# A change to a kernel

A Trainium2 kernel in raw Bass. Each change is traced through the code before it is run; then its result is given, and at the end why.

## The inputs

From the reference program:

~~~python
D_MODEL = 1024
BATCH = 1
SEQ = 512
DEPTH = 2
POOL_GROUPS = 4
POOL_WINDOWS = (2, 4, 8, 16)
POOL_WIDTH = 3 * D_MODEL // 8
POOL_GROUP_DIM = POOL_WIDTH // POOL_GROUPS
CONV_WIDTH = 3 * D_MODEL // 8
HEAD_DIM = 64
DIL_CONFIGS = ((128, 1), (512, 4), (2048, 16))
HEADS_PER_GROUP = 4
ATTN_HEADS = HEADS_PER_GROUP * len(DIL_CONFIGS)
ATTN_WIDTH = ATTN_HEADS * HEAD_DIM
ATTN_OUT_WIDTH = HEADS_PER_GROUP * HEAD_DIM
ROT_DIM = HEAD_DIM // 4
ROPE_THETA = 500000.0
QUERY_BLOCK = 128
N_BRANCHES = 3
IN_SPLITS = (POOL_WIDTH, CONV_WIDTH, CONV_WIDTH, CONV_WIDTH, ATTN_WIDTH, ATTN_WIDTH, ATTN_WIDTH, N_BRANCHES * D_MODEL)
IN_WIDTH = POOL_WIDTH + 3 * CONV_WIDTH + 3 * ATTN_WIDTH + N_BRANCHES * D_MODEL
MEM_LEN = 256
MEM_HEADS = 4
MEM_HEAD_DIM = D_MODEL // 8
MEM_WIDTH = MEM_HEADS * MEM_HEAD_DIM
D_FF = ((8 * D_MODEL // 3 + 127) // 128) * 128
CONV_K = 3
RMS_EPS = 1e-6
GRID_W = 64
CTX_LEN = 256
ROPE_THETA_2 = 10000.0
ROPE_FREQS = HEAD_DIM // 4
A_HEADS = 8
def setup_inputs(seed=0):
    out = dict(first_inputs(seed))
    for name, value in second_inputs(seed + 1).items():
        if name != "x":
            out[name + "_2"] = value
    return out
def setup_inputs(seed=0):
    import zlib
    import numpy as np
    out = dict(_drawn_inputs(seed))
    spreads = {}
    factors = {'b_mod_2': 2.853,
     'norm_g_2': 4.641,
     'qk_norm_a_2': 8.0,
     'diff_lambda_2': 5.485,
     'diff_subln_2': 8.0,
     'sink_c_2': 8.0,
     'rpb_d_2': 8.0}
    for name, (base, spread) in spreads.items():
        noise = np.random.default_rng([zlib.crc32(name.encode()), seed]).standard_normal(out[name].shape)
        drawn = base * np.exp(spread * noise) if base else spread * noise
        out[name] = __import__('jax').numpy.asarray(drawn.astype(out[name].dtype))
    for name, factor in factors.items():
        out[name] = (out[name] * factor).astype(out[name].dtype)
    return out
~~~

## The kernel

This version passes the check below. Parts that the changes do not touch are left out, as marked.

~~~python
from contextlib import ExitStack, contextmanager
import concourse.bass as bass
from concourse import mybir
ALU = mybir.AluOpType
ACT = mybir.ActivationFunctionType
AX = mybir.AxisListType
F32 = mybir.dt.float32
F32R = mybir.dt.float32r
I32 = mybir.dt.int32
P = 128
DEPTH = 2
D = 1024
KB = D // P
T = 512
TC = 256
# ... lines 16 to 18 left out
POOL = 3
HEADS = 4
QKV = 6
MIX_IN = 4 * POOL + 3 * QKV
FF = 2816 // P
DOWN_UNITS = -(-FF // KB)
C_BX, C_BB, C_BC, C_Q, C_K, C_V = POOL, 2 * POOL, 3 * POOL, 4 * POOL, 4 * POOL + QKV, 4 * POOL + 2 * QKV
G_MIX, G_MIXP, G_MEM, G_MEMP, G_KV, G_FFN, G_FFNP = (KB * i for i in range(7))
C_SCALE = 7 * KB
C_CONVB = C_SCALE + POOL
C_CONVF = C_CONVB + 3 * POOL
NPAR = C_CONVF + 3 * FF
SPLIT_AHEAD = 2
# ... lines 32 to 39 left out
MOD_CHUNK = 6
MOD_LAYER = MOD_CHUNK * KB
# ... lines 42 to 48 left out
DR = 14
BW = DR * HD
# ... lines 51 to 56 stand in the diff
    def __init__(self, *names):
        self.n = {name: 0 for name in names}
        self.var = {name: 0 for name in names}
    def at(self, name, more=0):
        return self.n[name] + more + self.var[name]
    def add(self, name, k=1):
        self.n[name] += k
    @contextmanager
    def loop(self, eng, count, **per):
        n0, v0 = dict(self.n), dict(self.var)
        with eng.Fori(0, count) as i:
            for name, k in per.items():
                self.var[name] = i * k + self.var[name]
            yield i
        for name in self.n:
            moved = self.n[name] - n0[name]
            assert moved == per.get(name, 0), (name, moved, per)
            self.n[name] = n0[name] + count * moved
            self.var[name] = v0[name]
def build(nc, stream, modw, crow, x, mem, params1, positions, consts, poolw, masks, ctx, params2, small2, rope2, band, rpb, out):
    with ExitStack() as stack:
        def sem(name):
            return stack.enter_context(nc.semaphore(name))
        top = [0]
        def place(name, shape, dt=F32, at=None):
            size = 1
            for s in shape[1:]:
                size *= s
            if at is None:
                at = top[0]
                top[0] += -(-size // 8) * 8
            return nc.alloc_sbuf_tensor_at(name, shape, dt, offset=base0 + 4 * at)
        base0 = -(-nc.sbuf_base // 32) * 32
        RAW = place("RAW", [P, RAW_SLOTS, D])
# ... lines 91 to 93 left out
        ONES = place("ONES", [P, P])
        COL = place("COL", [P, 16])
        at_par = top[0]
        PAR = place("PAR", [P, DEPTH, NPAR])
        PL = place("PL", [P, NPAR])
# ... lines 99 to 106 left out
        X = place("X", [P, KB, T])
        S0 = top[0]
        SCR_N = 4608
# ... lines 110 to 112 left out
        RS = place("RS", [P, TA], at=S0 + 3 * TA)
        TMP = place("TMP", [P, 2, TA], at=S0 + 4 * TA)
        Z = top[0]
        HHI = place("HHI", [P, KB, T], F32R, at=Z)
        HLO = place("HLO", [P, KB, T], F32R, at=Z + KB * T)
        HVAL = place("HVAL", [P, KB, T], at=Z + KB * T)
        Y = place("Y", [P, KB, T], at=Z)
        ZU = Z + 2 * KB * T
        U = place("U", [P, MIX_IN, T], at=ZU)
        ZB = ZU + MIX_IN * T
        BHI = place("BHI", [P, KB, T], F32R, at=ZB)
        BLO = place("BLO", [P, KB, T], F32R, at=ZB + KB * T)
        ZT = ZB + 2 * KB * T
# ... lines 126 to 129 left out
        CROW = [place(f"CROW{v}", [P, D], at=at) for v, at in enumerate((ZT - D, ZT + 3 * T + 8 + 2 * P))]
        MODW = [place(f"MODW{s}", [P, D], at=S0 + SCR_N - (2 - s) * D) for s in range(2)]
        top1 = ZT + 3 * T + 8 + 2 * P + D
        PU = place("PU", [P, 5, T + 16], at=S0)
        CB = place("CB", [P, 2, T + 2], at=S0 + 5 * (T + 16))
# ... lines 135 to 151 left out
        KV = place("KV", [P, KB, TC], at=ZB)
        VM = place("VM", [P, 2, HEADS * P], at=ZB + KB * TC)
        QM = place("QM", [P, HEADS, T], at=ZB + KB * TC + 2 * HEADS * P)
# ... lines 155 to 157 left out
        FHI = place("FHI", [P, FF, T], F32R, at=ZU)
        FLO = place("FLO", [P, FF, T], F32R, at=ZU + FF * T)
# ... lines 160 to 166 stand in the diff
        at2 = [Z]
        def place2(name, shape, dt=F32):
# ... lines 169 to 213 left out
        FLAT = PS[:].rearrange("p b n -> p (b n)")
# ... lines 215 to 320 left out
        def skewed(half):
            row = HD * (2 * HD - 1)
            return bass.AP(tensor=bias_rows.tensor, offset=(1 - half) * row + HD - 1,
# ... lines 324 to 335 stand in the diff
        val_ready, hi_ready, lo_ready = sem("val_ready"), sem("hi_ready"), sem("lo_ready")
        pooled, pool_mixed = sem("pooled"), sem("pool_mixed")
        vt_done, vt_ready, roped = sem("vt_done"), sem("vt_ready"), sem("roped")
# ... lines 339 to 342 left out
        conv_ready, silu_ready = sem("conv_ready"), sem("silu_ready")
        rows_in, in2, ctx_in = sem("rows_in"), sem("in2"), sem("ctx_in")
        modw_in = [sem(f"modw_in{s}") for s in range(2)]
        crow_in, crow_ready, mod_used = sem("crow_in"), sem("crow_ready"), sem("mod_used")
# ... lines 347 to 349 left out
        sq_summed = sem("sq_summed")
# ... lines 351 to 365 left out
        kept_high, kept_low, first_low = sem("kept_high"), sem("kept_low"), sem("first_low")
# ... lines 367 to 373 stand in the diff
        @block.sync
# ... lines 375 to 385 stand in the diff
            sp.dma_start(MASK0[:], masks[:, 0:T + 3]).then_inc(consts_in, 16)
            sp.dma_start(MASK12[:], masks[:, T + 3:T + 3 + 2 * P]).then_inc(consts_in, 16)
            sp.dma_start(MEM[:], mem).then_inc(mem_in, 16)
            def stream_in(first, last):
                with sp.Fori(first, last) as i:
                    for s in range(RAW_SLOTS):
                        sp.wait_ge(split_ready, i * RAW_SLOTS + (s + 1 - RAW_SLOTS))
# ... lines 393 to 404 left out
        def _(pool):
            for l in range(DEPTH):
                before_up = (l + 1) * UNITS_1 - DOWN_UNITS * KB - 2 * FF
                if l:
                    pool.wait_ge(mod_used, l * MOD_LAYER)
                pool.wait_ge(units_done, before_up - 2 * HEADS - KB)
# ... lines 411 to 420 stand in the diff
            def grid_bias(j):
                pool.wait_ge(grid_in, 64 * (j + 1))
                for h in range(2):
                    b = GRID_BIAS[j % 2][h].rearrange("p (d c) -> p d c", c=HD)
                    nc.gpsimd.tensor_tensor(b, b, CMASK[:].unsqueeze(1).to_broadcast([P, DR, HD]), ALU.add).then_inc(grid_ready, 1)
# ... lines 426 to 484 left out
        def _(pe):
            m = Marks(*MARKS)
            def products(out, slot, b, hi, lo, start, stop):
                nc.tensor.matmul(out, WH[:, slot, b * P:(b + 1) * P], hi, start=start, stop=False)
                nc.tensor.matmul(out, WH[:, slot, b * P:(b + 1) * P], lo, start=False, stop=False)
                return nc.tensor.matmul(out, WL[:, slot, b * P:(b + 1) * P], hi, start=False, stop=stop)
            def unit_in():
                pe.wait_ge(split_ready, m.at("units", 1))
                return m.n["units"] % SLOTS
# ... lines 494 to 521 stand in the diff
                        last = products(bank(3 * slots[0]), slots[0], k, hi[:, k, :], lo[:, k, :], k == 0, k == KB - 1)
                        if k == KB - 1:
                            unit_out(last)
                    if k >= LAG:
                        last = products(bank(3 * slots[1]), slots[1], k - LAG, hi[:, k - LAG, :], lo[:, k - LAG, :], k == LAG, k == KB + LAG - 1)
                unit_out(last)
            def keep_clock(count):
                for _ in range(count):
                    nc.tensor.matmul(bank(5, P), ONES[:], IDENT[:], start=True, stop=True)
# ... lines 531 to 538 left out
            def sum_squares(n, clock=18):
                keep_clock(clock)
                for k in range(KB):
                    m.add("sq")
                    pe.wait_ge(sq_ready, m.at("sq"))
                    for c0 in range(0, n, T):
                        c1 = min(c0 + T, n)
                        last = nc.tensor.matmul(FLAT[:, 6 * T + c0:6 * T + c1], ONES[:], SQ[:, k % 2, c0:c1], start=k == 0, stop=k == KB - 1,
                                                skip_group_check=True)
                    last.then_inc(sq_summed, 1)
# ... lines 549 to 573 left out
            def memory_sums():
                for k in range(KB):
                    m.add("sq")
# ... lines 577 to 589 stand in the diff
                    m.add("pool", 16)
# ... lines 591 to 678 left out
                for q in range(3 * KB):
# ... lines 680 to 711 left out
                    first = q // 3 % 3
# ... lines 713 to 737 left out
                m.add("mem", KB)
# ... lines 739 to 748 stand in the diff
                        last = nc.tensor.transpose(PS[:, 4 + c, hh * P:(hh + 1) * P], KV[:, HEADS + hh, c * P:(c + 1) * P], IDENT[:])
                    last.then_inc(vt_done, 1)
                m.add("vtr", 2)
                pe.wait_ge(vt_ready, m.at("vtr"))
# ... lines 753 to 769 left out
                pe.wait_ge(lo_ready, m.at("lo"))
                for _ in range(HEADS):
                    slot = unit_in()
                    set_in(slot)
                    for b in range(KB):
                        last = products(bank(3 * slot + b // 4), slot, b, OMHI[:, b % 4, :], OMLO[:, b % 4, :], b % 4 == 0, b % 4 == 3)
# ... lines 776 to 783 stand in the diff
                m.add("lo", FF)
                pe.wait_ge(lo_ready, m.at("lo"))
                pe.sem_inc(passed, 1)
                with m.loop(pe, KB // 2, units=2 * DOWN_UNITS, use0=1, use1=1):
                    for p in range(2):
                        set_in(p)
                        for k in range(FF):
                            if k % KB == 0:
                                slot = unit_in()
                            last = products(bank(3 * p), slot, k % KB, FHI[:, k, :], FLO[:, k, :], k == 0, k == FF - 1)
# ... lines 794 to 801 stand in the diff
                parts = ((bank(3 * slot), slice(0, T)), (bank(3 * slot + 1, TC), slice(T, TA)))[:2 if full else 1]
                for k in range(KB):
                    if ready:
                        m.add("lo")
                        pe.wait_ge(lo_ready, m.at("lo"))
# ... lines 807 to 813 left out
            def chunk2_pair(hi, lo, fulls):
                slots = [(m.n["units"] + x) % SLOTS for x in range(2)]
# ... lines 816 to 1095 left out
        def _(act):
            m = Marks(*MARKS)
            A = nc.scalar.activation
            def unit_wait():
                m.add("units")
                act.wait_ge(units_done, m.at("units"))
                return (m.n["units"] - 1) % SLOTS
            def split_high():
                s, d = m.n["w"] % RAW_SLOTS, m.n["w"] % SLOTS
                m.add(f"lap{s}")
                m.add("w")
                act.wait_ge(landed[s], m.at(f"lap{s}") * 16)
                if m.n["w"] > SLOTS:
                    act.wait_ge(units_done, m.at("w", -SLOTS))
                A(WH[:, d, :], RAW[:, s, :], ACT.Copy).then_inc(high_split, 1)
            def take(dst, n=T):
                p = unit_wait()
                m.add(f"use{p}")
                A(dst, PS[:, 3 * p:3 * p + 1, 0:n], ACT.Copy).then_inc(taken[p], 1)
                split_high()
# ... lines 1116 to 1119 left out
            def squares(src, n, before=None):
                for k in range(KB):
                    if before is not None:
                        before(k)
                    dst = square_slot(k)
                    src(k, dst, n)
                m.add("sqt", KB - 1)
            def squares_summed(src, n):
                for k in range(KB):
                    if k >= 2:
                        act.wait_ge(sq_summed, m.at("sum", k - 1))
                    src(k, SQ[:, k % 2, :], n)
                m.add("sum", KB)
# ... lines 1133 to 1136 left out
            def root(n, dst=None, src=None, summed=False):
                if summed:
                    act.wait_ge(sq_summed, m.at("sum"))
                else:
                    m.add("stat")
                    act.wait_ge(stat_done, m.at("stat"))
                inverse_root(RS[:, 0:n] if dst is None else dst, FLAT[:, 6 * T:6 * T + n] if src is None else src).then_inc(root_ready, 1)
# ... lines 1144 to 1149 left out
            def of_x(k, dst, n):
                m.add("x")
                act.wait_ge(x_ready, m.at("x"))
                A(dst[:, 0:n], X[:, k, :], ACT.Square, scale=D ** -0.5).then_inc(sq_ready, 1)
            def high(dst, src, sem_=None):
# ... lines 1155 to 1162 stand in the diff
                def exps(n):
                    m.add("max")
# ... lines 1165 to 1168 left out
                for n in range(count):
                    if n + 1 < count:
                        exps(n + 1)
# ... lines 1172 to 1181 stand in the diff
                    A(MEM_SQ[:, k, :], MEM[:, k, :], ACT.Square, scale=D ** -0.5).then_inc(sq_ready, 1)
                m.add("sum", KB)
            def memory_root():
                act.wait_ge(sq_summed, m.at("sum"))
# ... lines 1186 to 1204 stand in the diff
                    A(RT[:], SIN[:], ACT.Sin, scale=0.5).then_inc(sin_ready, 1)
                    A(COS[:], SIN[:], ACT.Sin).then_inc(sin_ready, 1)
# ... lines 1207 to 1225 left out
                def gate(dst, bk):
# ... lines 1227 to 1287 left out
                    if i == 2:
                        unit_passed()
# ... lines 1290 to 1301 stand in the diff
                    A(VM[:, c, :], bank(4 + c), ACT.Copy).then_inc(vt_ready, 1)
                attention(16, 2, lambda n: FLAT[:, 2 * (n % 2) * T:2 * (n % 2) * T + TC], P ** -0.5, plain_probs)
                for hh in range(HEADS):
                    m.add("otd")
                    act.wait_ge(ot_done, m.at("otd"))
                    A(OMHI[:, hh, :], bank(hh), ACT.Copy).then_inc(hi_ready, 1)
                def of_mo(k, dst, n):
# ... lines 1309 to 1313 left out
                    sq = A(dst[:, 0:n], bank(3 * p + k % 2), ACT.Square, scale=D ** -0.5)
                    sq.then_inc(taken[p] if k % 2 else sq_ready, 1)
                    if k % 2:
                        split_high()
# ... lines 1318 to 1335 stand in the diff
                        unit_wait()
# ... lines 1337 to 1343 stand in the diff
                        if k < KB - 1 or part < DOWN_UNITS - 1:
                            split_high()
                    m.add(f"use{k % 2}")
                    A(Y[:, k, :], bank(3 * (k % 2)), ACT.Copy)
                    A(dst[:, 0:n], bank(3 * (k % 2)), ACT.Square, scale=D ** -0.5).then_inc(taken[k % 2], 1)
# ... lines 1349 to 1353 left out
                squares(of_down, T)
# ... lines 1355 to 1363 stand in the diff
            def spans(full):
                return ((0, slice(0, T)), (1, slice(T, TA)))[:2 if full else 1]
            def squares_x(full, ctx_first):
                for k in range(KB):
                    if k >= 2:
                        act.wait_ge(sq_summed, m.at("sum", k - 1))
# ... lines 1370 to 1593 left out
        def _(dve):
# ... lines 1595 to 1599 left out
            STT = nc.vector.scalar_tensor_tensor
            def split_low():
                s, d = m.n["w"] % RAW_SLOTS, m.n["w"] % SLOTS
                m.add(f"lap{s}")
                m.add("w")
                dve.wait_ge(high_split, m.at("w"))
                TT(WL[:, d, :], RAW[:, s, :], WH[:, d, :].bitcast(F32), ALU.subtract).then_inc(split_ready, 1)
            def par(c):
                return PL[:, c:c + 1]
# ... lines 1609 to 1621 left out
            def y_arrived(k):
                for j in ((0, 1) if k == 1 else (k,)):
                    m.add(f"use{j % 2}")
                for p in range(2) if k == 1 else (k % 2,):
                    dve.wait_ge(taken[p], m.at(f"use{p}", 1))
            def root_inverse(n):
                m.add("root")
                dve.wait_ge(root_ready, m.at("root"))
                dve.sem_inc(passed, 1)
            def low(dst, src, hi):
# ... lines 1632 to 1645 stand in the diff
                    dve.drain()
                    for b in (k, k + 1):
                        TT(X[:, b, :], X[:, b, :], Y[:, b, :], ALU.add).then_inc(x_ready, 1)
# ... lines 1649 to 1656 stand in the diff
                else:
                    m.add("sq", KB)
# ... lines 1659 to 1681 left out
            nc.vector.memset(MX[:], 0.0).then_inc(taken[0], 1)
            nc.vector.memset(DEN[:], 0.0).then_inc(taken[1], 1)
# ... lines 1684 to 1692 stand in the diff
                nc.vector.tensor_copy(POS, SIN[:].bitcast(I32))
# ... lines 1694 to 1700 left out
                for part in TURN_PARTS:
                    STT(ANG, TURN, -part, ANG, ALU.mult, ALU.add)
                    dve.drain()
                TS(SIN[:], ANG, PI_IN, -PI_IN, ALU.min, ALU.max).then_inc(ang_ready, 1)
                split_low()
                dve.wait_ge(sin_ready, 2)
                TS(SIN[:], COS[:], COL[:, 2:3], None, ALU.mult)
                TT(RT[:], RT[:], RT[:], ALU.mult)
                dve.drain()
                TS(COS[:], RT[:], -2.0, 1.0, ALU.mult, ALU.add)
                dve.drain()
# ... lines 1712 to 1720 stand in the diff
                def split_behind(c):
                    while m.n["w"] < first + SPLIT_AHEAD + c + 1:
                        split_low()
                dve.drain()
# ... lines 1725 to 1735 stand in the diff
                        TT(PU[:, w + 1, 16:], PU[:, w, 16:], PU[:, w, 16 - s:16 - s + T], ALU.add)
# ... lines 1737 to 1742 left out
                    for r, w in rows:
# ... lines 1744 to 1746 left out
                        dve.drain()
# ... lines 1748 to 1753 stand in the diff
                    TT(CB[:, 0, 2:], U[:, C_BC + c, :], U[:, C_BX + c, :], ALU.mult)
# ... lines 1755 to 1835 left out
                for i in range(KB):
# ... lines 1837 to 1845 left out
                    TT(MT[:, i % 2, :], MT[:, i % 2, :], PART[:, i, :], ALU.add).then_inc(merge_done, 1)
                    split_low()
                    m.add("hi")
                    dve.wait_ge(hi_ready, m.at("hi"))
                    STT(MLO[:, i, :], MT[:, i % 2, :], 0.5, MHI[:, i, :].bitcast(F32), ALU.mult, ALU.subtract).then_inc(lo_ready, 1)
                    if i == 2:
# ... lines 1852 to 1864 stand in the diff
                root_inverse(T)
# ... lines 1866 to 1878 stand in the diff
                m.add("units", HEADS)
# ... lines 1880 to 1885 left out
                def mo_arrived(k):
# ... lines 1887 to 1889 left out
                    if k % 2:
                        m.add(f"use{k // 2 % 2}")
                        dve.wait_ge(taken[k // 2 % 2], m.at(f"use{k // 2 % 2}", 1))
                    else:
                        m.add("sq")
                        dve.wait_ge(sq_ready, m.at("sq"))
                for k in range(KB):
                    add_squares(k, T, mo_arrived)
# ... lines 1898 to 1904 stand in the diff
                def modulation(u, v, s):
                    if v == 0:
                        m.add(f"modw{s}")
                        dve.wait_ge(modw_in[s], m.at(f"modw{s}") * 16)
                    dve.sem_inc(passed, 1)
                    TTR(MODW[s][:] if v else FLAT[:, 6 * T:6 * T + D], MODW[s][:], CROW[v][:], 1.0, 0.0, ALU.mult, ALU.add, MODT[:, s, v:v + 1])
# ... lines 1911 to 1938 stand in the diff
                for k in range(KB):
# ... lines 1940 to 1946 left out
                split_low()
# ... lines 1948 to 1954 stand in the diff
            dve.wait_ge(in2, 32)
# ... lines 1956 to 2212 left out
    units = []
# ... lines 2214 to 2246 left out
    stream = np.stack(units).reshape(len(units), P, D)
# ... lines 2248 to 2251 left out
    par = np.stack([np.concatenate([columns(a[n][l]) for n in (
        "norm_mix_pre", "norm_mix_post", "norm_mem_pre", "norm_mem_post", "norm_memkv", "norm_ffn_pre", "norm_ffn_post",
        "pool_scale", "conv_b_w", "conv_ffn_w")], axis=1) for l in range(DEPTH)], axis=1)
# ... lines 2255 to 2313 left out
~~~

## The check

Each version is built for the chip and then run in the instruction-level simulator with its race detector on. The run must end, and the outputs must be finite and agree with the reference within bounds. A version can fail by a data race, a semaphore race, a deadlock, NaN or inf, wrong values, a read of memory that it has not written, or a refusal by the build. The simulator fills memory that was never written with NaN and refuses most reads of bytes that still belong to an earlier tile.

## Change 1, to the kernel above

~~~diff
--- before.py
+++ after.py
@@ -51,6 +51,7 @@
 BIAS_HEADS = 2 * HEADS
 STAGED_AT = 13
 LAG = 4
+RAW_LAG = 2
 RAW_SLOTS = 4
 SLOTS = 2
 class Marks:
@@ -160,7 +161,9 @@
         FT = place("FT", [P, 1, T], at=S0)
         FC = place("FC", [P, 1, T], at=S0 + T)
         UA = place("UA", [P, 1, T + 8], at=S0 + 2 * T)
-        assert 3 * T + 8 <= SCR_N - 2 * D
+        SQ_RAW = place("SQ_RAW", [P, 3, T], at=S0)
+        RF = place("RF", [P, T], at=S0 + 3 * T + 16)
+        assert 4 * T + 16 <= SCR_N - 2 * D
         assert ZU + 2 * FF * T <= ZT - D and ZU + (C_Q + KB) * T + 2 * KB * TC <= ZB
         limit = (nc.sbuf_usable_end - base0) // 4
         assert top1 <= limit, (top1, limit)
@@ -324,12 +327,16 @@
                            ap=[[(DR + 1) * row, BIAS_HEADS], [2 * HD - 2, HD], [row, DR], [1, HD]])
         def bank(b, n=T):
             return PS[:, b, 0:n]
+        def mix_gain(l):
+            return lambda k: PAR[:, l, G_MIX + k:G_MIX + k + 1]
+        UP_TAKEN = (28, 81)
         landed = [sem(f"landed{s}") for s in range(RAW_SLOTS)]
         high_split, split_ready, units_done = sem("high_split"), sem("split_ready"), sem("units_done")
         ones_in, par_in, x_part = sem("ones_in"), sem("par_in"), [sem(f"x_part{j}") for j in range(4)]
         taken = [sem("taken0"), sem("taken1")]
         consts_in, mem_in, pool_in, stored = sem("consts_in"), sem("mem_in"), sem("pool_in"), sem("stored")
         passed = sem("passed")
+        raw_read, up_scaled, gate_scaled = sem("raw_read"), sem("up_scaled"), sem("gate_scaled")
         tables_ready, sin_ready, ang_ready = sem("tables_ready"), sem("sin_ready"), sem("ang_ready")
         x_ready, sq_ready, sq_taken = sem("x_ready"), sem("sq_ready"), sem("sq_taken")
         stat_done, root_ready = sem("stat_done"), sem("root_ready")
@@ -367,7 +374,7 @@
         grid_in, grid_ready = sem("grid_in"), sem("grid_ready")
         RAW_LAPS = tuple(f"lap{s}" for s in range(RAW_SLOTS))
         MARKS = ("sum", "of", "qkh", "qks", "vh", "vs", "r", "sc", "comb", "ptl", "modw0", "modw1", "crow", "modu", "relu", "y", "hsq", "bias", "in2", "units", "use0", "use1", "consts", "mem", "pool", "x", "sq", "sqt", "stat", "root", "val", "hi", "lo", "pooled", "mixed",
-                 "vt", "vtr", "roped", "s", "max", "exp", "pt", "pts", "o", "otk", "merge", "gate", "ab", "conv", "silu", "otd", "inverse", "sums", "w") + RAW_LAPS
+                 "vt", "vtr", "roped", "s", "max", "exp", "pt", "pts", "o", "otk", "merge", "gate", "ab", "conv", "silu", "otd", "inverse", "sums", "rawr", "ups", "gts", "w") + RAW_LAPS
         block = stack.enter_context(nc.Block())
         n_units = DEPTH * UNITS_1 + DEPTH * UNITS_2
         QUAD = {name: 1 for name in RAW_LAPS} | {"w": RAW_SLOTS}
@@ -375,11 +382,15 @@
         def _(sp):
             sp.dma_start(ONES[:], consts[:, P:2 * P]).then_inc(ones_in, 16)
             sp.dma_start(COL[:], consts[:, 2 * P:2 * P + 16]).then_inc(ones_in, 16)
+            sp.dma_start(PAR[:], params1).then_inc(par_in, 16)
+            def first_units(s0, s1):
+                for s in range(s0, s1):
+                    sp.dma_start(RAW[:, s, :], stream[s, :, :]).then_inc(landed[s], 16)
             for j in range(4):
                 sp.dma_start(X[:, 2 * j:2 * j + 2, :], x[:, 2 * j:2 * j + 2, :]).then_inc(x_part[j], 16)
-            sp.dma_start(PAR[:], params1).then_inc(par_in, 16)
-            for s in range(RAW_SLOTS):
-                sp.dma_start(RAW[:, s, :], stream[s, :, :]).then_inc(landed[s], 16)
+                if j == 1:
+                    first_units(0, SPLIT_AHEAD)
+            first_units(SPLIT_AHEAD, RAW_SLOTS)
             sp.dma_start(SIN[:].bitcast(I32), positions.partition_broadcast(P)).then_inc(consts_in, 16)
             sp.dma_start(IDENT[:], consts[:, 0:P]).then_inc(consts_in, 16)
             sp.dma_start(INV16[:].rearrange("p a b -> p (a b)"), consts[:, 2 * P + 16:2 * P + 64]).then_inc(consts_in, 16)
@@ -411,10 +422,21 @@
                 for v in range(2):
                     pool.dma_start(CROW[v][:], crow[v * D:(v + 1) * D].partition_broadcast(P)).then_inc(crow_in, 16)
                 pool.wait_ge(units_done, before_up + 1)
-                for u in range(MOD_LAYER):
+                def load_modulation(u):
                     if u >= 2:
                         pool.wait_ge(mod_used, l * MOD_LAYER + u - 1)
                     pool.dma_start(MODW[u % 2][:], modw[l * MOD_LAYER + u, :, :]).then_inc(modw_in[u % 2], 16)
+                load_modulation(0)
+                load_modulation(1)
+                for j in range(FF):
+                    pool.wait_ge(taken[0], UP_TAKEN[l] + j + 1)
+                    nc.gpsimd.tensor_tensor(UA[:, 0, 8:8 + T], UA[:, 0, 8:8 + T], RF[:], ALU.mult).then_inc(up_scaled, 1)
+                    if j:
+                        load_modulation(j + 1)
+                    pool.wait_ge(silu_ready, l * FF + j + 1)
+                    nc.gpsimd.tensor_tensor(FC[:, 0, :], FC[:, 0, :], RF[:], ALU.mult).then_inc(gate_scaled, 1)
+                for u in range(FF + 1, MOD_LAYER):
+                    load_modulation(u)
             def keep_low(dst, src, hi, n):
                 pool.wait_ge(kept_high, n)
                 nc.gpsimd.tensor_tensor(dst, src, hi.bitcast(F32), ALU.subtract).then_inc(kept_low, 1)
@@ -494,28 +516,55 @@
             def unit_out(last):
                 last.then_inc(units_done, 1)
                 m.add("units")
-            def set_in(p):
-                pe.wait_ge(taken[p], m.at(f"use{p}", 1))
+            def set_in(p, behind=0):
+                pe.wait_ge(taken[p], m.at(f"use{p}", 1 - behind))
                 m.add(f"use{p}")
             def sets_idle():
                 for p in range(2):
                     pe.wait_ge(taken[p], m.at(f"use{p}", 1))
-            def chunk(hi, lo, n=T, ready=False):
+            def chunk(hi, lo, n=T, ready=False, behind=0):
                 slot = unit_in()
-                set_in(slot)
+                set_in(slot, behind)
                 for k in range(KB):
                     if ready:
                         m.add("lo")
                         pe.wait_ge(lo_ready, m.at("lo"))
                     last = products(bank(3 * slot, n), slot, k, hi[:, k, 0:n], lo[:, k, 0:n], k == 0, k == KB - 1)
                 unit_out(last)
-            def chunk_pair(hi, lo):
+            def raw_pair(hi, lo, sums, more, release=False):
                 slots = [(m.n["units"] + x) % SLOTS for x in range(2)]
-                keep_clock(16)
+                keep_clock(18)
                 pe.wait_ge(split_ready, m.at("units", 2))
                 for slot in slots:
                     set_in(slot)
+                for k in range(KB + RAW_LAG):
+                    if k < KB:
+                        if sums:
+                            m.add("sq")
+                            pe.wait_ge(sq_ready, m.at("sq"))
+                            nc.tensor.matmul(FLAT[:, 6 * T:7 * T], ONES[:], SQ_RAW[:, k % 3, :], start=k == 0, stop=k == KB - 1,
+                                             skip_group_check=True).then_inc(sq_summed, 1)
+                        m.add("lo")
+                        pe.wait_ge(lo_ready, m.at("lo"))
+                        last = products(bank(3 * slots[0] + more), slots[0], k, hi[:, k, :], lo[:, k, :], k == 0, k == KB - 1)
+                        if k == KB - 1:
+                            unit_out(last)
+                    if k >= RAW_LAG:
+                        c = k - RAW_LAG
+                        last = products(bank(3 * slots[1] + more), slots[1], c, hi[:, c, :], lo[:, c, :], c == 0, c == KB - 1)
+                        if release and c < KB - 1:
+                            last.then_inc(raw_read, 1)
+                unit_out(last)
+            def chunk_pair(hi, lo, behind=0):
+                slots = [(m.n["units"] + x) % SLOTS for x in range(2)]
+                if not behind:
+                    keep_clock(16)
+                    pe.wait_ge(split_ready, m.at("units", 2))
+                for slot in slots:
+                    set_in(slot, behind)
                 for k in range(KB + LAG):
+                    if behind and k in (0, LAG):
+                        pe.wait_ge(split_ready, m.at("units", 1 + (k == LAG)))
                     if k < KB:
                         m.add("lo")
                         pe.wait_ge(lo_ready, m.at("lo"))
@@ -577,13 +626,13 @@
                     pe.wait_ge(sq_ready, m.at("sq"))
                     nc.tensor.matmul(FLAT[:, 6 * T:6 * T + TC], ONES[:], MEM_SQ[:, k, :], start=k == 0, stop=k == KB - 1).then_inc(sq_summed, 1)
             pe.wait_ge(ones_in, 32)
-            sum_squares(T, 0)
             pe.wait_ge(consts_in, 16 * 5)
             for l in range(DEPTH):
-                chunk_pair(HHI, HLO)
+                raw_pair(HHI, HLO, True, 1, release=True)
+                chunk_pair(HHI, HLO, behind=1)
                 if l == 0:
                     memory_sums()
-                with m.loop(pe, (C_V - 2) // 2, units=2, use0=1, use1=1):
+                with m.loop(pe, (C_V - 4) // 2, units=2, use0=1, use1=1):
                     chunk(HHI, HLO)
                     chunk(HHI, HLO)
                 def mixed_pools():
@@ -739,10 +788,10 @@
                 pe.wait_ge(mem_ready, m.at("mem"))
                 for _ in range(KB):
                     chunk(NHI, NLO, TC)
+                raw_pair(HHI, HLO, False, 1)
                 statistics(T)
-                chunk_pair(HHI, HLO)
                 for _ in range(HEADS - 2):
-                    chunk(HHI, HLO)
+                    chunk(HHI, HLO, behind=1)
                 sets_idle()
                 for c in range(2):
                     for hh in range(HEADS):
@@ -776,8 +825,7 @@
                     unit_out(last)
                 m.add("sq", KB // 2)
                 statistics(T)
-                sum_squares(T)
-                chunk_pair(HHI, HLO)
+                raw_pair(HHI, HLO, True, 0)
                 with m.loop(pe, FF - 1, units=2, use0=1, use1=1):
                     chunk(HHI, HLO)
                     chunk(HHI, HLO)
@@ -794,8 +842,6 @@
                             if k % KB == KB - 1 or k == FF - 1:
                                 unit_out(last)
                 statistics(T)
-                if l < DEPTH - 1:
-                    sum_squares(T)
             def chunk2(hi, lo, full, ready=False):
                 slot = unit_in()
                 set_in(slot)
@@ -1155,8 +1201,24 @@
                 m.add("val")
                 act.wait_ge(val_ready, m.at("val"))
                 A(dst, src, ACT.Copy).then_inc(hi_ready, 1)
-            def norm_high(n=T):
+            def raw_high(k, gain):
+                A(HHI[:, k, :], X[:, k, :], ACT.Identity, scale=gain(k)).then_inc(hi_ready, 1)
+            def raw_and_squares(gain, arrived):
                 for k in range(KB):
+                    arrived(k)
+                    if k >= 3:
+                        act.wait_ge(sq_summed, m.at("sum", k - 2))
+                    A(SQ_RAW[:, k % 3, :], X[:, k, :], ACT.Square, scale=D ** -0.5).then_inc(sq_ready, 1)
+                    raw_high(k, gain)
+                m.add("sum", KB)
+            def x_arrived(k):
+                m.add("x")
+                act.wait_ge(x_ready, m.at("x"))
+            def unit_spent():
+                unit_wait()
+                split_high()
+            def norm_high(ks=range(KB), n=T):
+                for k in ks:
                     high(HHI[:, k, :], HVAL[:, k, 0:n])
             def attention(count, kblocks, source, scale, p):
                 n_keys = kblocks * P
@@ -1172,10 +1234,12 @@
                     m.add("pt")
                     act.wait_ge(pt_done, m.at("pt"))
                     A(PTS[:, n % 2, 0:n_keys], FLAT[:, 4 * T:4 * T + n_keys], ACT.Copy).then_inc(pts_ready, 1)
-            def of_x0(k, dst, n):
+            def x_landed(k):
+                if k == 4:
+                    for _ in range(SPLIT_AHEAD):
+                        split_high()
                 if k % 2 == 0:
                     act.wait_ge(x_part[k // 2], 16)
-                A(dst[:, 0:n], X[:, k, :], ACT.Square, scale=D ** -0.5).then_inc(sq_ready, 1)
             def memory_squares():
                 act.wait_ge(mem_in, 16)
                 for k in range(KB):
@@ -1186,19 +1250,23 @@
                 inverse_root(MR[:], FLAT[:, 6 * T:6 * T + TC]).then_inc(mr_ready, 1)
             act.preload_act_table(ACT.Ln)
             act.wait_ge(ones_in, 32)
-            squares_summed(of_x0, T)
-            for _ in range(SPLIT_AHEAD):
-                split_high()
-            root(T, summed=True)
+            act.wait_ge(par_in, 16)
+            raw_and_squares(mix_gain(0), x_landed)
             m.add("mem", 16)
             for l in range(DEPTH):
+                root(T, summed=True)
                 act.wait_ge(layer_ready, l + 1)
                 act.dma_start(POOLW[:], poolw[l, :, :, :]).then_inc(pool_in, 16)
-                norm_high()
+                unit_spent()
+                norm_high((0, 1))
+                unit_spent()
+                norm_high(range(2, KB))
+                for c in range(2):
+                    p = (m.n["units"] - 2 + c) % SLOTS
+                    m.add(f"use{p}")
+                    A(U[:, c, :], bank(3 * p + 1), ACT.Copy).then_inc(taken[p], 1)
                 if l == 0:
                     memory_squares()
-                for c in range(2):
-                    take(U[:, c, :].unsqueeze(1))
                 if l == 0:
                     memory_root()
                     act.wait_ge(ang_ready, 1)
@@ -1290,12 +1358,18 @@
                 squares(of_y, T)
                 act.preload_act_table(ACT.Ln)
                 root(T)
-                squares(of_x, T, before=lambda k: take(KV[:, k:k + 1, :], TC))
+                def of_x_raw(k, dst, n):
+                    of_x(k, dst, n)
+                    raw_high(k, lambda k: PL[:, G_MEM + k:G_MEM + k + 1])
+                squares(of_x_raw, T, before=lambda k: take(KV[:, k:k + 1, :], TC))
                 act.preload_act_table(ACT.Ln)
+                unit_spent()
+                unit_spent()
                 root(T)
-                norm_high()
-                for c in range(HEADS):
-                    take(QM[:, c:c + 1, :])
+                unit_spent()
+                unit_spent()
+                m.add("use0", HEADS // 2)
+                m.add("use1", HEADS // 2)
                 for c in range(2):
                     m.add("vt")
                     act.wait_ge(vt_done, m.at("vt"))
@@ -1318,18 +1392,21 @@
                 squares(of_mo, T)
                 act.preload_act_table(ACT.Ln)
                 root(T)
-                squares_summed(of_x, T)
                 act.preload_act_table(ACT.Ln)
-                root(T, summed=True)
-                norm_high()
-                act.preload_act_table(ACT.Silu)
-                m.add("crow", 2)
-                act.wait_ge(crow_in, m.at("crow") * 16)
-                for v in range(2):
-                    A(CROW[v][:], CROW[v][:], ACT.Silu).then_inc(crow_ready, 1)
-                with m.loop(act, FF // 2, units=4, use0=2, use1=2, conv=2, **QUAD) as i:
+                raw_and_squares(lambda k: PL[:, G_FFN + k:G_FFN + k + 1], x_arrived)
+                root(T, dst=RF[:], summed=True)
+                assert m.n["use0"] + 1 == UP_TAKEN[l], m.n["use0"]
+                def condition():
+                    act.preload_act_table(ACT.Silu)
+                    m.add("crow", 2)
+                    act.wait_ge(crow_in, m.at("crow") * 16)
+                    for v in range(2):
+                        A(CROW[v][:], CROW[v][:], ACT.Silu).then_inc(crow_ready, 1)
+                def up_chunks(i, first=False):
                     for b in range(2):
                         take(UA[:, 0:1, 8:8 + T])
+                        if first and b == 0:
+                            condition()
                         m.add("conv")
                         act.wait_ge(conv_ready, m.at("conv"))
                         A(FC[:, 0, :], FC[:, 0, :], ACT.Silu).then_inc(silu_ready, 1)
@@ -1337,7 +1414,10 @@
                         split_high()
                         m.add("use1")
                         act.wait_ge(taken[1], m.at("use1", 1))
-                        A(FHI[:, bass.ds(2 * i + b, 1), :], FT[:, 0:1, :], ACT.Copy).then_inc(hi_ready, 1)
+                        A(FHI[:, b:b + 1, :] if first else FHI[:, bass.ds(2 * i + (b + 2), 1), :], FT[:, 0:1, :], ACT.Copy).then_inc(hi_ready, 1)
+                up_chunks(0, first=True)
+                with m.loop(act, FF // 2 - 1, units=4, use0=2, use1=2, conv=2, **QUAD) as i:
+                    up_chunks(i)
                 def of_down(k, dst, n):
                     for part in range(DOWN_UNITS):
                         unit_wait()
@@ -1355,9 +1435,8 @@
                 act.preload_act_table(ACT.Ln)
                 root(T)
                 if l < DEPTH - 1:
-                    squares_summed(of_x, T)
                     act.preload_act_table(ACT.Ln)
-                    root(T, summed=True)
+                    raw_and_squares(mix_gain(l + 1), x_arrived)
             act.dma_start(SM[:], small2.partition_broadcast(P)).then_inc(in2, 16)
             act.dma_start(HEAD_ONES, params2[:, PAR2_N:PAR2_N + P]).then_inc(in2, 16)
             act.wait_ge(ctx_in, 32)
@@ -1632,14 +1711,25 @@
                 m.add("hi")
                 dve.wait_ge(hi_ready, m.at("hi"))
                 TT(dst, src, hi.bitcast(F32), ALU.subtract).then_inc(lo_ready, 1)
+            def raw_low(k, gain):
+                m.add("hi")
+                dve.wait_ge(hi_ready, m.at("hi"))
+                STT(HLO[:, k, :], X[:, k, :], gain(k), HHI[:, k, :].bitcast(F32), ALU.mult, ALU.subtract).then_inc(lo_ready, 1)
             def norm_apply(gain):
                 dve.drain()
                 for k in range(KB + 1):
+                    if k < KB - 1:
+                        m.add("rawr")
+                        dve.wait_ge(raw_read, m.at("rawr"))
+                    elif k == KB - 1:
+                        dve.wait_ge(units_done, m.at("units", 2))
+                    if k in (1, 3):
+                        split_low()
                     if k < KB:
                         STT(HVAL[:, k, :], X[:, k, :], par(gain + k), RS[:, 0:T], ALU.mult, ALU.mult).then_inc(val_ready, 1)
                     if k:
                         low(HLO[:, k - 1, :], HVAL[:, k - 1, :], HHI[:, k - 1, :])
-            def residual(gain, add, between=None):
+            def residual(gain, add, between=None, raw=None):
                 for k in range(0, KB, 2):
                     for b in (k, k + 1):
                         STT(Y[:, b, :], Y[:, b, :], par(gain + b), RS[:, 0:T], ALU.mult, ALU.mult)
@@ -1649,8 +1739,14 @@
                     if k and add:
                         for b in (k - 2, k - 1):
                             add_squares(b, T, sq_arrived)
+                    if k and raw is not None:
+                        for b in (k - 2, k - 1):
+                            raw_low(b, raw)
                     if between is not None:
                         between()
+                if raw is not None:
+                    for b in (KB - 2, KB - 1):
+                        raw_low(b, raw)
                 if add:
                     for b in (KB - 2, KB - 1):
                         add_squares(b, T, sq_arrived)
@@ -1684,9 +1780,11 @@
             dve.wait_ge(ones_in, 32)
             dve.wait_ge(par_in, 16)
             m.add("sq", 2 * KB)
-            for _ in range(SPLIT_AHEAD):
-                split_low()
-            root_inverse(T)
+            for k in range(KB):
+                if k == 4:
+                    for _ in range(SPLIT_AHEAD):
+                        split_low()
+                raw_low(k, mix_gain(0))
             def rope_tables():
                 dve.wait_ge(consts_in, 16 * 5)
                 POS, ANG, TURN = COS[:], PU[:, 0, 0:T], PU[:, 1, 0:T]
@@ -1712,9 +1810,10 @@
             for l in range(DEPTH):
                 nc.vector.tensor_copy(PL[:], PAR[:, l, :]).then_inc(layer_ready, 1)
                 dve.drain()
-                norm_apply(G_MIX)
+                root_inverse(T)
                 use = {0: m.n["use0"], 1: m.n["use1"]}
                 first = m.n["w"] - SPLIT_AHEAD
+                norm_apply(G_MIX)
                 def chunk_in(c):
                     m.n[f"use{c % 2}"] = use[c % 2] + c // 2 + 1
                     dve.wait_ge(taken[c % 2], m.at(f"use{c % 2}", 1))
@@ -1725,11 +1824,13 @@
                 if l == 0:
                     rope_tables()
                 nc.vector.memset(PU[:, :, 0:16], 0.0)
-                nc.vector.memset(CB[:, :, 0:2], 0.0)
                 for c in range(POOL):
                     chunk_in(c)
                     split_behind(2 * c)
-                    nc.vector.tensor_copy(PU[:, 0, 16:], U[:, c, :])
+                    if c < 2:
+                        TT(PU[:, 0, 16:], U[:, c, :], RS[:, 0:T], ALU.mult)
+                    else:
+                        nc.vector.tensor_copy(PU[:, 0, 16:], U[:, c, :])
                     dve.drain()
                     for w in range(c + 2):
                         s = 1 << w
@@ -1748,6 +1849,7 @@
                         TT(U[r, c, 0:16], PU[r, w, 16:32], PU[r, 0, 16:32], ALU.subtract)
                         dve.drain()
                     dve.drain().then_inc(pooled, 1)
+                nc.vector.memset(CB[:, :, 0:2], 0.0)
                 for c in range(POOL):
                     split_behind(C_BC + c)
                     chunk_in(C_BC + c)
@@ -1852,13 +1954,9 @@
                         split_low()
                         m.add("units")
                     dve.drain()
-                def post(gain, next_gain, last=False):
+                def post(gain, raw):
                     root_inverse(T)
-                    residual(gain, False)
-                    if not last:
-                        root_inverse(T)
-                    if next_gain is not None:
-                        norm_apply(next_gain)
+                    residual(gain, False, raw=raw)
                 for k in range(KB):
                     add_squares(k, T, y_arrived)
                     split_low()
@@ -1866,13 +1964,21 @@
                 def split_two():
                     for _ in range(2):
                         split_low()
-                residual(G_MIXP, True, between=split_two)
+                residual(G_MIXP, True, between=split_two, raw=lambda k: par(G_MEM + k))
                 m.add("use0", 4)
                 m.add("use1", 4)
                 m.add("units", KB + KB)
+                def head_in(c):
+                    dve.wait_ge(units_done, m.at("units", c + 1))
+                    p = (m.n["units"] + c) % SLOTS
+                    TT(QM[:, c, :], bank(3 * p + (c < 2)), RS[:, 0:T], ALU.mult).then_inc(taken[p], 1)
+                split_low()
+                split_low()
                 root_inverse(T)
-                norm_apply(G_MEM)
-                for _ in range(HEADS):
+                head_in(0)
+                head_in(1)
+                for c in range(2, HEADS):
+                    head_in(c)
                     split_low()
                 m.add("use0", 2)
                 m.add("use1", 2)
@@ -1898,7 +2004,8 @@
                     if k % 2:
                         split_low()
                 m.add("units", HEADS)
-                post(G_MEMP, G_FFN)
+                post(G_MEMP, lambda k: par(G_FFN + k))
+                root_inverse(T)
                 dve.drain()
                 nc.vector.memset(UA[:, 0, 0:8], 0.0)
                 m.add("crow", 2)
@@ -1911,28 +2018,34 @@
                     if v == 1:
                         dve.drain().then_inc(mod_used, 1)
                         nc.vector.tensor_copy(MODL[:, u, :], MODT[:, s:s + 1, :])
-                dve.wait_ge(crow_ready, m.at("crow"))
-                with m.loop(dve, FF // 2, use0=2, use1=2, units=4, silu=2, hi=2, modw0=1, modw1=1, **QUAD) as i:
+                def up_chunks(i, first=False):
                     for b in range(2):
-                        j = 2 * i + b
+                        j = b if first else 2 * i + (b + 2)
+                        at = (lambda n: slice(n, n + 1)) if first else (lambda n: bass.ds(n, 1))
                         m.add("use0")
-                        dve.wait_ge(taken[0], m.at("use0", 1))
-                        TS(FC[:, 0, :], UA[:, 0, 8:8 + T], PL[:, bass.ds(j + C_CONVF + 2 * FF, 1)], None, ALU.mult)
+                        split_low()
+                        m.add("ups")
+                        dve.wait_ge(up_scaled, m.at("ups"))
+                        TS(FC[:, 0, :], UA[:, 0, 8:8 + T], PL[:, at(j + C_CONVF + 2 * FF)], None, ALU.mult)
                         dve.drain()
-                        STT(FC[:, 0, :], UA[:, 0, 7:7 + T], PL[:, bass.ds(j + C_CONVF + FF, 1)], FC[:, 0, :], ALU.mult, ALU.add)
+                        STT(FC[:, 0, :], UA[:, 0, 7:7 + T], PL[:, at(j + C_CONVF + FF)], FC[:, 0, :], ALU.mult, ALU.add)
                         dve.drain()
-                        STT(FC[:, 0, :], UA[:, 0, 6:6 + T], PL[:, bass.ds(j + C_CONVF, 1)], FC[:, 0, :], ALU.mult, ALU.add).then_inc(conv_ready, 1)
+                        STT(FC[:, 0, :], UA[:, 0, 6:6 + T], PL[:, at(j + C_CONVF)], FC[:, 0, :], ALU.mult, ALU.add).then_inc(conv_ready, 1)
+                        if first and b == 0:
+                            dve.wait_ge(crow_ready, m.at("crow"))
+                        modulation(at(j), 0, b)
                         split_low()
-                        modulation(bass.ds(j, 1), 0, b)
-                        m.add("silu")
-                        dve.wait_ge(silu_ready, m.at("silu"))
+                        m.add("gts")
+                        dve.wait_ge(gate_scaled, m.at("gts"))
                         m.add("units", 2)
                         dve.wait_ge(units_done, m.at("units"))
                         TT(FT[:, 0, :], FC[:, 0, :], bank(3), ALU.mult).then_inc(taken[1], 1)
                         m.add("use1")
-                        split_low()
-                        low(FLO[:, bass.ds(j, 1), :], FT[:, 0:1, :], FHI[:, bass.ds(j, 1), :])
-                        modulation(bass.ds(j, 1), 1, b)
+                        modulation(at(j), 1, b)
+                        low(FLO[:, at(j), :], FT[:, 0:1, :], FHI[:, at(j), :])
+                up_chunks(0, first=True)
+                with m.loop(dve, FF // 2 - 1, use0=2, use1=2, units=4, ups=2, gts=2, hi=2, modw0=1, modw1=1, **QUAD) as i:
+                    up_chunks(i)
                 m.add("units", DOWN_UNITS * KB)
                 dve.drain()
                 u = FF
@@ -1948,7 +2061,7 @@
                 assert u == MOD_LAYER, u
                 dve.drain()
                 nc.vector.tensor_copy(MOD[:, l * MOD_LAYER:(l + 1) * MOD_LAYER, :], MODL[:])
-                post(G_FFNP, None, l == DEPTH - 1)
+                post(G_FFNP, mix_gain(l + 1) if l < DEPTH - 1 else None)
             dve.drain()
             dve.wait_ge(ctx_in, 32)
             TT(MOD[:], MOD[:], BMOD.unsqueeze(2).to_broadcast([P, MOD_UNITS, 2]), ALU.add)
~~~

### Trace

1. The hunks, in order.
- Constants: `RAW_LAG = 2`.
- Scratch: `SQ_RAW` [P,3,T] at S0, `RF` [P,T] at S0+1552, with a new assert.
- Helpers: `mix_gain`, `UP_TAKEN = (28, 81)`; semaphores `raw_read`, `up_scaled`, `gate_scaled`; marks `rawr`, `ups`, `gts`.
- sync: `PAR` moves ahead of X; units 0 and 1 are loaded after X part 1, units 2 and 3 after X part 3.
- pool: 2 × 22 multiplies by `RF` on `UA` and `FC`, between modulation loads.
- PE: `behind` in `set_in`, `chunk` and `chunk_pair`; new `raw_pair`; the opening `sum_squares(T, 0)` and the later `sum_squares(T)` calls go; heads use `raw_pair` on banks 1 and 4.
- ACT: `raw_high`, `raw_and_squares`, `x_landed`, `unit_spent`; first up pair peeled.
- DVE: `raw_low`, new waits in `norm_apply`, `raw=` in `residual`, `head_in`, peeled up pair, start sequence changed.

2. Scratch space. `UA` spans S0+1024 to S0+1544, `RF` spans S0+1552 to S0+2064, and the `MODW` buffers begin at S0+4608−2048 = S0+2560. The assert reads 4·512+16 = 2064 <= 2560 and holds. `SQ_RAW` ends at S0+1536, below `RF`. No allocation beyond the existing scratch is added.

3. sync loads. All four X parts, PAR, the four units and the five constant loads are issued with no wait between them. Every one of `landed[0..3]`, `x_part`, `par_in` and `consts_in` (5 × 16) therefore fills without help from any compute engine. A start-up stall cannot come from sync.

4. `UP_TAKEN`. After the assert point, `use0` grows by FF = 22 for the up chunks and KB/2 = 4 for down, 26 in all. The two constants differ by 53, so 27 uses precede the up phase in each layer. The initial memset increment on `taken[0]` makes 27+1 = 28, and 28+53 = 81. The merge's share lies in omitted lines, but the ACT assert would stop the build on a mismatch, and the two constants agree with each other.

5. The start of the kernel on PE. The removed call is `sum_squares(T, 0)`, which needed only `sq_ready` and fed `sq_summed` before any weight was split. PE now waits `ones_in` and `consts_in`, then enters `raw_pair(HHI, HLO, True, 1, release=True)`. Its first lines are `keep_clock(18)`, then `pe.wait_ge(split_ready, m.at("units", 2))`, with units at 0: split_ready >= 2. Only after that comes the `k` loop, whose matmul on `SQ_RAW[:, k % 3, :]` does `.then_inc(sq_summed, 1)`. Thus no `sq_summed` increment exists until two units are split into WH/WL.

6. Who supplies split_ready? `split_low` on DVE increments it after `dve.wait_ge(high_split, m.at("w"))`. At the start DVE runs `for k in range(KB): if k == 4: for _ in range(SPLIT_AHEAD): split_low()`, then `raw_low(k, mix_gain(0))`. So before the first `split_low`, DVE runs raw_low for k = 0, 1, 2, 3, with `dve.wait_ge(hi_ready, ...)` at 1, 2, 3, 4.

7. Who supplies hi_ready and high_split? ACT runs `raw_and_squares(mix_gain(0), x_landed)`, traced by trips:
- k=0: `x_landed(0)` waits x_part[0]; Square into slot 0, sq_ready 1; raw_high, hi_ready 1.
- k=1: Square into slot 1, sq_ready 2; hi_ready 2.
- k=2: waits x_part[1]; slot 2, sq_ready 3; hi_ready 3.
- k=3: `x_landed(3)` does nothing, since 3 is odd and not 4. Then `if k >= 3: act.wait_ge(sq_summed, m.at("sum", k - 2))`, with `sum` at 0, asks sq_summed >= 1.
The two `split_high()` calls sit in `x_landed` under `if k == 4`, after this wait in ACT's program.

8. Is the k=3 wait met? sq_summed is 0 until PE's first `SQ_RAW` matmul, which stands behind split_ready >= 2. split_ready is 0 until DVE's first `split_low`. DVE is held in `raw_low(3)` at hi_ready >= 4, and ACT has given 3. Even without that hold, `split_low` needs high_split >= 1, which ACT gives only at k=4. The ring is ACT (sq_summed >= 1) → PE (split_ready >= 2) → DVE (hi_ready >= 4, then high_split >= 1) → ACT.

9. Could another increment break the ring? The printed lines that raise sq_summed are `sum_squares` (no longer called at the start), `memory_sums` (after `raw_pair` and `chunk_pair` on PE) and `raw_pair` itself. split_ready comes from `split_low` only; high_split from `split_high` only. The pool's first layer is held on `units_done` marks that need finished units. The memsets on `taken[0]` and `taken[1]` satisfy only `set_in`, which follows the stuck wait. Engine queue depth does not help: the Trainium skill describes the ScalarE queue as strict FIFO, so the split at k=4 cannot pass the wait at k=3. Nothing breaks the ring.

10. Would other layers show it? For l=1, the splits for the next units are made in earlier phases, so the wait in `raw_pair` is normally met before its squares. The FFN pair likewise has its units split during the memory-output phase. The fault is specific to the first call, where the split-ahead is placed behind a slot reuse.

11. Remaining places, briefly. `behind=1` in `chunk_pair` waits one release fewer, and the raw pair lies in banks 1 and 4 while this pair writes banks 0 and 3, so unreleased results are not overwritten. `norm_apply` consumes `raw_read` seven times, matching the seven releases for c = 0..6, and takes `units_done` >= units+2 for c = 7. In the up loop, pool waits `taken[0]` and `silu_ready` before writing `UA` and `FC`, and DVE waits `up_scaled` and `gate_scaled` before reading them. `UA`, `FC` and `RF` are all SBUF, so GpSimd touches no PSUM. `head_in` multiplies one PSUM input by SBUF `RS`, which is legal for VectorE. No earlier fault appears here.

12. Weighing: at start-up three engines wait on one another before the first weight product, on every schedule and regardless of data. No value, race or uninitialised read is reached before it, and no printed build rule is broken. The run is forecast to stall at ACT's k=3 wait, with PE at split_ready >= 2 and DVE at hi_ready >= 4.

Verdict before the run: it deadlocks (chance of passing: 3 in 100).

### Result

The version deadlocked.

~~~text
DeadlockException: Deadlock detected!
simulate(): machine quiescent with 17 timeline(s) still parked — deadlock:
  core 0 I-1265: parked on SemWait { wait: SyncWait { sync_type: semaphore, id: 105, ant_name: Some("split_ready"), wait_mode: sem_ge_imm, wait_value: Some(2), wait_reg: None }, receive_overhead_ns: 12 }
  core 0 I-13341: parked on SemWait { wait: SyncWait { sync_type: semaphore, id: 171, ant_name: Some("sq_summed"), wait_mode: sem_ge_imm, wait_value: Some(1), wait_reg: None }, receive_overhead_ns: 8 }
  core 0 I-17432: parked on SemWait { wait: SyncWait { sync_type: semaphore, id: 132, ant_name: Some("hi_ready"), wait_mode: sem_ge_imm, wait_value: Some(4), wait_reg: None }, receive_overhead_ns: 7 }
[cut]
~~~

## Trying a fix

Steps 5 to 8 found this ring. The message matches: PE is parked on `split_ready` 2, ACT on `sq_summed` 1, DVE on `hi_ready` 4; its remainder is cut. Both `k == 4` placements need moving, before ACT's first slot wait and before `raw_low(3)`.

~~~diff
--- before.py
+++ after.py
@@ -1236,5 +1236,5 @@
                     A(PTS[:, n % 2, 0:n_keys], FLAT[:, 4 * T:4 * T + n_keys], ACT.Copy).then_inc(pts_ready, 1)
             def x_landed(k):
-                if k == 4:
+                if k == 3:
                     for _ in range(SPLIT_AHEAD):
                         split_high()
@@ -1782,5 +1782,5 @@
             m.add("sq", 2 * KB)
             for k in range(KB):
-                if k == 4:
+                if k == 3:
                     for _ in range(SPLIT_AHEAD):
                         split_low()
~~~

At k=3 `x_landed` now gives two `high_split` increments before ACT waits on `sq_summed`. DVE needs only `hi_ready` 3 before its two splits, so `split_ready` reaches 2 and PE can sum square 0. Counts and space stay unchanged, and the loads of units 0 and 1 wait for no engine. The risk is a second fault, in the normalised rewrite, `head_in` or the pool's scaling, that never ran; left-out lines keep that risk substantial. Chance of passing: 70 in 100.

The patched version passed the check.

The run confirms that placing both splits at k=3 cures the fault; the patched version was not run on a chip. The two edits were tested together, and by the printed code neither would do alone: with ACT's splits alone moved, DVE still waits for `hi_ready` 4 before its first split, and with DVE's alone moved, `high_split` stays at 0. The splits keep their number; ACT's square and `raw_high` for k=3 now come behind the landing of units 0 and 1. PE's `split_ready` wait inside `raw_pair` was another place to mend, by moving it behind the first square's sum.

## Why change 1 failed

The deciding rule comes from the code: a three-slot reuse wait must not stand before the splits that the slot's releaser itself waits for before it frees the slot. The passing kernel before the change ran `sum_squares(T, 0)` ahead of `chunk_pair`, so the opening sums did not wait for split weights. A chip would hang too, since these are the program's own semaphore waits and the Trainium skill's strict FIFO for ScalarE's queue lets no later split pass; no chip run was made.

The trace in hindsight. The verdict was right. Step 8 decided it, and steps 5 to 7 supplied the values that it joins. Step 4 leaned on left-out merge lines, though 22 + 4 = 26 and 53 − 26 = 27 hold. The failing run stopped before the phases of steps 10 and 11; the patched version ran through them and passed, so no second fault showed there. The deadlock settles step 9's doubt whether some other increment breaks the ring: none did.

To carry over. When a reduction is fused into a weight product, check that no wait which the consumer meets before it frees the buffer depends, directly or through another engine, on work that stands behind the producer's buffer-reuse wait: run the first trips through the first reuse of a slot on every engine, with the start-up splits placed in program order.
